# A change to a kernel

A Trainium2 kernel in Tile. Each change is traced through the code before it is run; then its result is given, and at the end why.

## The inputs

From the reference program:

~~~python
D_MODEL = 1024
BATCH = 1
SEQ = 128
DEPTH = 2
DEC_BATCH = 1
DEC_SEQ = 512
PAST_LEN = 128
GRID_W = 64
HEAD_DIM = 64
GROUP_W = D_MODEL // 4
N_HEADS_GRP = GROUP_W // HEAD_DIM
DA_SUB = HEAD_DIM // 2
CONV_K = 3
MLA_Q_RANK = 256
MLA_KV_RANK = 128
MLA_NOPE = 64
MLA_ROPE = 32
MLA_V = 64
MLA_SCALE = (MLA_NOPE + MLA_ROPE) ** -0.5
NA_WIN_H = 8
NA_WIN_W = 16
NA_COL_BLOCK = 16
NA_BAND_W = 2 * NA_WIN_W
ROPE_BASE = 10000.0
Q_BLOCK = 128
EPS = 1e-6
NEG_INF = -1e30
IN_SIZES = (GROUP_W,) * 8 + (MLA_Q_RANK, MLA_KV_RANK, MLA_ROPE, GROUP_W) + (GROUP_W,) * 4
D_IN = sum(IN_SIZES)
kernel_name = 'hybrid_parallel_groups_flow_step'
_drawn_inputs = setup_inputs
def setup_inputs(seed: int = 0) -> dict:
    key = jax.random.key(seed)
    ks = jax.random.split(key, 24)
    H = N_HEADS_GRP
    def nrm(k, shape, s):
        return jax.random.normal(k, shape, jnp.float32) * s
    return {
        'x_prompt': nrm(ks[0], (BATCH, SEQ, D_MODEL), 1.0),
        'x_sample': nrm(ks[1], (DEC_BATCH, DEC_SEQ, D_MODEL), 1.0),
        'cache_a_k': nrm(ks[2], (DEC_BATCH, DEPTH, PAST_LEN, H, HEAD_DIM), 1.0),
        'cache_a_v': nrm(ks[3], (DEC_BATCH, DEPTH, PAST_LEN, H, HEAD_DIM), 1.0),
        'cache_c_kv': nrm(ks[4], (DEC_BATCH, DEPTH, PAST_LEN, MLA_KV_RANK), 1.0),
        'cache_c_kpe': nrm(ks[5], (DEC_BATCH, DEPTH, PAST_LEN, MLA_ROPE), 1.0),
        'cache_d_k': nrm(ks[6], (DEC_BATCH, DEPTH, PAST_LEN, H, HEAD_DIM), 1.0),
        'cache_d_v': nrm(ks[7], (DEC_BATCH, DEPTH, PAST_LEN, H, HEAD_DIM), 1.0),
        'c': nrm(ks[8], (DEC_BATCH, D_MODEL), 1.0),
        'c_ctx': nrm(ks[9], (D_MODEL,), 1.0),
        'ada_w': nrm(ks[10], (DEPTH, D_MODEL, 3 * D_MODEL), 0.5 * D_MODEL ** -0.5),
        'ada_b': nrm(ks[11], (DEPTH, 3 * D_MODEL), 0.01),
        'norm_g': 1.0 + nrm(ks[12], (DEPTH, D_MODEL), 0.05),
        'w_in': nrm(ks[13], (DEPTH, D_MODEL, D_IN), D_MODEL ** -0.5),
        'da_lambda': nrm(ks[14], (DEPTH, 4, DA_SUB), 0.1),
        'da_subln_g': 1.0 + nrm(ks[15], (DEPTH, HEAD_DIM), 0.05),
        'conv_w': nrm(ks[16], (DEPTH, CONV_K, GROUP_W), CONV_K ** -0.5),
        'mla_q_norm_g': 1.0 + nrm(ks[17], (DEPTH, MLA_Q_RANK), 0.05),
        'mla_w_uq': nrm(ks[18], (DEPTH, MLA_Q_RANK, H * (MLA_NOPE + MLA_ROPE)), MLA_Q_RANK ** -0.5),
        'mla_kv_norm_g': 1.0 + nrm(ks[19], (DEPTH, MLA_KV_RANK), 0.05),
        'mla_w_ukv': nrm(ks[20], (DEPTH, MLA_KV_RANK, H * (MLA_NOPE + MLA_V)), MLA_KV_RANK ** -0.5),
        'na_rpb': nrm(ks[21], (DEPTH, H, 2 * NA_WIN_H - 1, 2 * NA_WIN_W - 1), 0.1),
        'w_out': nrm(ks[22], (DEPTH, D_MODEL, D_MODEL), D_MODEL ** -0.5),
        'final_norm_g': 1.0 + nrm(ks[23], (D_MODEL,), 0.05),
    }
def setup_inputs(seed=0):
    import zlib
    import numpy as np
    out = dict(_drawn_inputs(seed))
    spreads = {}
    factors = {'cache_a_k': 3.368,
     'cache_a_v': 3.11,
     'cache_c_kv': 8.0,
     'cache_c_kpe': 8.0,
     'cache_d_k': 6.331,
     'cache_d_v': 5.354,
     'ada_b': 4.071,
     'da_lambda': 4.115,
     'da_subln_g': 8.0,
     'mla_q_norm_g': 8.0,
     'mla_w_uq': 3.275,
     'na_rpb': 64.0}
    for name, (base, spread) in spreads.items():
        noise = np.random.default_rng([zlib.crc32(name.encode()), seed]).standard_normal(out[name].shape)
        drawn = base * np.exp(spread * noise) if base else spread * noise
        out[name] = __import__('jax').numpy.asarray(drawn.astype(out[name].dtype))
    for name, factor in factors.items():
        out[name] = (out[name] * factor).astype(out[name].dtype)
    return out
~~~

## The kernel

This version passes the check below. Parts that the changes do not touch are left out, as marked.

~~~python
# ... lines 1 to 4 stand in the diff
import concourse.tile as tile
import concourse.bacc as bacc
from concourse import mybir
from concourse._compat import with_exitstack
from concourse.bass_utils import run_bass_kernel_spmd
F32 = mybir.dt.float32
F32R = mybir.dt.float32r
AF = mybir.ActivationFunctionType
OP = mybir.AluOpType
AX = mybir.AxisListType
# ... lines 15 to 21 stand in the diff
H = 4
EPS = 1e-6
NEG = -1e30
# ... lines 25 to 29 left out
C_W = 928
BIAS_OFF = (0, 384, 896, 1408)
BIAS_W = 1792
def pieces():
    out, off = {}, 0
    for name, n, kk in TM_CHUNKS:
        out[name] = []
        for i in range(8 // kk):
            out[name].append((off, kk, n))
            off += 128 * kk * n
    for name in FM_TILES:
        out[name] = [(off, 8, 128)]
# ... lines 42 to 115 stand in the diff
    def wpiece(l, name, idx):
        off, kk, n = PIECES[name][idx]
# ... lines 118 to 128 stand in the diff
        return v(hi), v(lo)
    def ada(l, groups):
# ... lines 131 to 145 stand in the diff
            for j in range(4):
                src = pb[:, 32 * j:32 * j + 2]
                if g < 4:
                    fb = 2 * g + j // 2
                    if j % 2 == 0:
                        V.tensor_scalar(modB[:, l, fb], src, sp[:, l, fb:fb + 1], None, op0=OP.add)
# ... lines 152 to 154 left out
                else:
                    fb = 4 * (g - 4) + j
                    V.tensor_scalar(modG[:, l, fb], src, sp[:, l, 16 + fb:17 + fb], None, op0=OP.add)
    def rms_rows(xv):
        acc = t640("acc")
        for kt in range(8):
            if kt == 0:
                S.activation(acc[:, :NT], xv[:, kt], AF.Square)
            else:
                sq = t640("sq")
                S.activation(sq[:, :NT], xv[:, kt], AF.Square)
                V.tensor_add(acc[:, :NT], acc[:, :NT], sq[:, :NT])
# ... lines 167 to 173 stand in the diff
        return rstd
    def h_stage(l, xv):
        rstd = rms_rows(xv)
        for kt in range(8):
            xr = t640("xr")
            V.tensor_mul(xr[:, :NT], xv[:, kt], rstd)
# ... lines 180 to 187 stand in the diff
        a01, a23, a4 = sctile(), sctile(), mmtile()
        accs = [a01[:, 0, :n], a01[:, 1, :n], a23[:, 0, :n], a23[:, 1, :n], a4[:, :n]]
        kt = 0
        for idx, (_, kk, _) in enumerate(PIECES[name]):
            wh, wl = wpiece(l, name, idx)
# ... lines 193 to 200 left out
    def tm_seq(l, name, evac):
        w = [wpiece(l, name, p) for p in range(2)]
        for t in range(5):
            acc = mmtile()
# ... lines 205 to 211 left out
    def fm_mm(wh, wl, evac):
        for hf in range(2):
            acc = mmtile()
# ... lines 215 to 220 left out
    def rope_tile(x, t, n):
        tmp = t640("ropet")
# ... lines 223 to 231 left out
        V.tensor_add(x, x, tmp[:, :32 * n])
    def stack_t(dst, views, m):
        pt = ttile().bitcast(F32R)
        for n, v in enumerate(views):
# ... lines 236 to 248 stand in the diff
    QT = (0, 1, 2, 3, 4)
    KT = (0, 1, 2, 3, 5, 4)
    def softmax(pv, src, scale, negscale):
        mx = small(1)
        V.tensor_reduce(mx, src, AX.XY if len(src.shape) == 3 else AX.X, OP.max)
        nb = small(1)
        V.tensor_scalar(nb, mx, negscale, None, op0=OP.mult)
        sm = small(1)
# ... lines 257 to 263 stand in the diff
    def t_split(blocks):
        pt = ttile()
# ... lines 266 to 277 stand in the diff
        nq = len(plist)
        w = 128 * nq
        po = ttile()
        per = 4 // nq
        done = 0
        for g in range(0, len(kidx), per):
            ks = kidx[g:g + per]
            hi, lo = t_split([p[:, (g + a) * 128:(g + a + 1) * 128] for a in range(len(ks)) for p in plist])
            for a, k in enumerate(ks):
                PE.matmul(po[:, :w], vs[:, k], hi[:, a * w:(a + 1) * w], start=(done == 0), stop=False)
                done += 1
                PE.matmul(po[:, :w], vs[:, k], lo[:, a * w:(a + 1) * w], start=False,
                          stop=(done == len(kidx)))
        av_evac(po, dst, 0, w)
    def gate_y(b, o_sb):
        V.tensor_mul(yt[:, b], yt[:, b], o_sb)
# ... lines 294 to 345 stand in the diff
            S.activation(sq[:, :, :, 32:64], qv, AF.Copy)
            V.tensor_sub(sq[:, :, :, 64:96], qv, sq[:, :, :, 0:32].bitcast(F32))
# ... lines 348 to 355 stand in the diff
            vs = vsplit(ast[:, :, 512 + 64 * h:576 + 64 * h])
            def unit(t, lat):
                pp, sums = [], []
                sm2 = small(2)
                for m in range(2):
                    sc = sctile()
                    q = qs[0:96, m, 128 * t:128 * t + 128]
                    p = t640("p")
                    if lat:
# ... lines 365 to 367 left out
                        src, pv, w = sc[:, :, :320], p[:, :NT].rearrange("p (h c) -> p h c", h=2), NT
                    else:
                        PE.matmul(sc[:, 0, :128], q, ks[0:96, m, 640:768], start=True, stop=True)
                        src, pv, w = sc[:, 0, :128], p[:, :128], 128
# ... lines 372 to 383 left out
            if h % 2:
                sqr = t640("osq")
                S.activation(sqr[:, :NT], osb, AF.Square)
                rst = t640("orst")
                for hf in range(2):
                    c = slice(hf * 320, (hf + 1) * 320)
                    pm = mmtile()
                    PE.matmul(pm[:, :320], bones, sqr[:, c], start=True, stop=True)
                    S.activation(rst[:, c], pm[:, :320], AF.Ln, bias=epst, scale=1.0 / 64)
# ... lines 393 to 411 stand in the diff
            blocks = []
            if t < 5:
# ... lines 414 to 420 stand in the diff
            PE.matmul(pk, hi[:, 0:128], ukl, start=False, stop=False)
            PE.matmul(pk, lo[:, 0:128], ukh, start=False, stop=True)
            evac_copy(cst[:, t, 416:928], pk)
            if t < 5:
                pq = ttile()
                for k in range(2):
                    c = slice(128 + 128 * k, 256 + 128 * k)
                    PE.matmul(pq[:, :384], hi[:, c], uqh[k], start=(k == 0), stop=False)
                    PE.matmul(pq[:, :384], hi[:, c], uql[k], start=False, stop=False)
                    PE.matmul(pq[:, :384], lo[:, c], uqh[k], start=False, stop=(k == 1))
# ... lines 431 to 437 stand in the diff
                evac_copy(yt[:, b, c], acc)
            fm_mm(wh, wl, ev_z)
        ytf = yt.rearrange("p b n -> p (b n)")
        S.activation(ytf, ytf, AF.Silu)
# ... lines 442 to 455 stand in the diff
            q3 = None
# ... lines 457 to 477 stand in the diff
            vs = vsplit(cst[:, :, 480 + 128 * h:544 + 128 * h])
            def unit(t, lat):
                sc = sctile()
                p = t640("p")
                qc = slice(128 * t, 128 * t + 128)
                for dst_, kc in (((sc[:, 0, :320], slice(0, 320)), (sc[:, 1, :320], slice(320, 640)))
# ... lines 484 to 487 left out
                if lat:
                    src, pv, w = sc[:, :, :320], p[:, :NT].rearrange("p (h c) -> p h c", h=2), NT
                else:
                    src, pv, w = sc[:, 0, :128], p[:, :128], 128
                s = softmax(pv, src, scc, -scc)
                r = small(1)
                V.reciprocal(r, s)
                V.tensor_scalar(p[:, :w], p[:, :w], r, None, op0=OP.mult)
                return p
            for qp in range(2):
                pl = [unit(2 * qp + a, True) for a in range(2)]
                av(vs, pl, (0, 1, 2, 3, 5), osb[hb:hb + 64, qp * 256:(qp + 1) * 256])
# ... lines 500 to 529 stand in the diff
                n = kc[1] - kc[0]
                qc = slice(128 * q, 128 * q + 128)
                PE.matmul(sc[:, 0, n0:n0 + n], qs[:, 0, qc], ks[:, 0, kc[0]:kc[1]], start=True, stop=False)
                PE.matmul(sc[:, 0, n0:n0 + n], qs[0:64, 1, qc], ks[0:64, 0, kc[0]:kc[1]],
# ... lines 534 to 536 left out
            for j in range(4):
                sc = sctile()
# ... lines 539 to 542 left out
                mx, nb, sm, r = small(1), small(1), small(1), small(1)
# ... lines 544 to 551 left out
            first = True
            for group in (((5, (0, 1, 2, 3)),), ((1, (0, 1, 2)),), ((2, (1, 2, 3)),),
# ... lines 554 to 556 left out
                hi, lo = t_split(blocks)
# ... lines 558 to 579 left out
        for f in range(2):
# ... lines 581 to 608 left out
            def ev_b(hf, c, acc):
                V.tensor_mul(cv_[:, c], acc, cv_[:, c])
            fm_mm(wh, wl, ev_b)
            gate_y(2 + f, cv_[:, :NT])
        if l == 0:
# ... lines 614 to 641 stand in the diff
    c[0:64, 128:192] = 1.0
    c[64:128, 192:256] = 1.0
    inv = (1.0 / (10000.0 ** (np.arange(0, 16, 2, dtype=np.float32) / np.float32(16)))).astype(np.float32)
    t = np.arange(LAT)
    ar = (t % ROWS).astype(np.float32)[:, None] * inv
    ac = (t // ROWS).astype(np.float32)[:, None] * inv
# ... lines 648 to 652 left out
def bias_layout(rpb):
# ... lines 654 to 658 left out
    for j, (lo, hi) in enumerate(((0, 256), (0, 384), (128, 512), (256, 512))):
        key = np.arange(lo, hi)
# ... lines 661 to 676 left out
    cv = np.stack([f["c"][0], f["c_ctx"]], axis=1)
# ... lines 678 to 683 left out
    sm = np.zeros((L, 128, 64), np.float32)
# ... lines 685 to 695 left out
    sizes = (256,) * 8 + (256, 128, 32, 256) + (256,) * 4
# ... lines 697 to 709 left out
        kt = 0
# ... lines 711 to 715 left out
    uq = f["mla_w_uq"].reshape(L, 2, 128, H, 96)
    uq = np.concatenate([uq[..., :64].reshape(L, 2, 128, 256), uq[..., 64:].reshape(L, 2, 128, 128)], axis=-1)
# ... lines 718 to 725 left out
    ins = {k: nc.dram_tensor(k, v.shape, F32, kind="ExternalInput").ap() for k, v in a.items()}
    shapes = {"yt": (8, 128, NT), "sak": (L, 128, 256), "sav": (L, 128, 256), "sckv": (L, 128, 128),
              "skpe": (L, 128, 32), "sdk": (L, 128, 256), "sdv": (L, 128, 256)}
    outs = {k: nc.dram_tensor(k, s, F32, kind="ExternalOutput").ap() for k, s in shapes.items()}
# ... lines 730 to 740 left out
~~~

## The check

Each version is built for the chip and then run in the instruction-level simulator with its race detector on. The run must end, and the outputs must be finite and agree with the reference within bounds. A version can fail by a data race, a semaphore race, a deadlock, NaN or inf, wrong values, a read of memory that it has not written, or a refusal by the build. The simulator fills memory that was never written with NaN and refuses most reads of bytes that still belong to an earlier tile. Tile gives a tile its slot at its first write; tiles of one tag take their slots in the order in which the code first writes them, while other ready work may be reordered; a deadlock over slots is found when the kernel is built.

## Change 1, to the kernel above

~~~diff
--- before.py
+++ after.py
@@ -1,4 +1,5 @@
 import math
+import re
 from contextlib import ExitStack
 import numpy as np
 import concourse.bass as bass
@@ -15,7 +16,8 @@
 PSUM = bass.MemoryType.PSUM
 DRAM = bass.MemoryType.DRAM
 L = 2
-TCKW = dict(schedule_with_timeline_sim=True)
+TCKW = {}
+DBG = 0
 D = 1024
 NT = 640
 LAT = 512
@@ -42,74 +44,322 @@
         off += 128 * 8 * 128
     return out, off
 PIECES, W_TOTAL = pieces()
+class View:
+    def __init__(self, root, chain, p, idx):
+        self.root, self.chain, self.p, self.idx = root, chain, p, idx
+    @property
+    def shape(self):
+        return (self.p[1] - self.p[0],) + self.idx.shape
+    def _then(self, step, p, idx):
+        return View(self.root, self.chain + (step,), p, idx)
+    def __getitem__(self, key):
+        k = key if isinstance(key, tuple) else (key,)
+        a = k[0]
+        p0, p1 = self.p
+        if isinstance(a, int):
+            p, idx = (p0 + a, p0 + a + 1), self.idx
+        else:
+            lo, hi, _ = a.indices(p1 - p0)
+            p, idx = (p0 + lo, p0 + hi), self.idx[k[1:]]
+        return self._then(("get", key), p, idx)
+    def rearrange(self, pattern, **sizes):
+        left, right = (re.findall(r"\([^)]*\)|\S+", x) for x in pattern.split("->"))
+        idx = self.idx
+        if left[0] == right[0]:
+            left, right = left[1:], right[1:]
+            dims = []
+            for token, n in zip(left, idx.shape):
+                names = token.strip("()").split()
+                known = [sizes.get(x) for x in names]
+                rest = n
+                for x in known:
+                    rest = rest // x if x else rest
+                dims += [(x, y or rest) for x, y in zip(names, known)]
+            order = [x for token in right for x in token.strip("()").split()]
+            names = [x for x, _ in dims]
+            idx = idx.reshape([y for _, y in dims]).transpose([names.index(x) for x in order])
+            size = dict(dims)
+            idx = idx.reshape([math.prod(size[x] for x in t.strip("()").split()) for t in right])
+        return self._then(("rearrange", pattern, sizes), self.p, idx)
+    def to_broadcast(self, shape):
+        return self._then(("broadcast", shape), self.p, np.broadcast_to(self.idx, tuple(shape)[1:]))
+    def bitcast(self, dtype):
+        return self._then(("bitcast", dtype), self.p, self.idx)
+    @property
+    def dtype(self):
+        return next((s[1] for s in reversed(self.chain) if s[0] == "bitcast"), self.root.dtype)
+    def box(self):
+        lo, hi = int(self.idx.min()), int(self.idx.max()) + 1
+        if self.root.space == "psum":
+            return (0, 128, lo // 512 * 512, -(-hi // 512) * 512)
+        return (*self.p, lo, hi)
+    def real(self):
+        ap = self.root.tile
+        for step in self.chain:
+            if step[0] == "get":
+                ap = ap[step[1]]
+            elif step[0] == "rearrange":
+                ap = ap.rearrange(step[1], **step[2])
+            elif step[0] == "broadcast":
+                ap = ap.to_broadcast(step[1])
+            else:
+                ap = ap.bitcast(step[1])
+        return ap
+class Planned(View):
+    def __init__(self, shape, dtype, tag, bufs, space):
+        self._dtype, self.tag, self.bufs, self.space = dtype, tag, bufs, space
+        self.full = tuple(shape)
+        n = math.prod(shape[1:])
+        super().__init__(self, (), (0, shape[0]), np.arange(n, dtype=np.int32).reshape(shape[1:]))
+        self.tile, self.left, self.ops, self.writes, self.reads = None, 0, [], [], []
+    @property
+    def dtype(self):
+        return self._dtype
+class Op:
+    __slots__ = ("n", "calls", "deps", "order", "prio", "cost", "tiles", "start", "end", "left",
+                 "users", "allocs", "engine")
+class Plan:
+    SAME, CROSS = 60, 200
+    def __init__(self):
+        self.ops, self.tags, self.offset = [], {}, 0
+    def tile(self, shape, dtype, name="t", tag=None, bufs=1, space="sbuf"):
+        t = Planned(shape, dtype, tag or name, bufs, space)
+        self.tags.setdefault(t.tag, []).append(t)
+        return t
+    def engine(self, *names):
+        plan = self
+        class Proxy:
+            def __getattr__(self, method):
+                return lambda *a, **k: plan.add({e: (method, a, k) for e in names})
+        return Proxy()
+    def add(self, calls):
+        op = Op()
+        op.n, op.calls, op.prio = len(self.ops), calls, len(self.ops) + self.offset
+        op.cost = {e: self.price(e, *c) for e, c in calls.items()}
+        method, args, kw = next(iter(calls.values()))
+        outs = [args[0]] + ([kw["accum_out"]] if kw.get("accum_out") is not None else [])
+        ins = [x for x in (*args[1:], *kw.values()) if isinstance(x, View) and x is not kw.get("accum_out")]
+        deps, tiles = set(), []
+        for v in ins:
+            if isinstance(v, View):
+                b = v.box()
+                deps.update(o for o, x in v.root.writes if _meet(b, x))
+        for v in outs:
+            if isinstance(v, View):
+                b = v.box()
+                r = v.root
+                deps.update(o for o, x in r.writes if _meet(b, x))
+                deps.update(o for o, x in r.reads if _meet(b, x))
+        for v in outs:
+            if isinstance(v, View):
+                b = v.box()
+                r = v.root
+                r.writes = [w for w in r.writes if not _inside(w[1], b)] + [(op.n, b)]
+                r.reads = [w for w in r.reads if not _inside(w[1], b)]
+                tiles.append(r)
+        for v in ins:
+            v.root.reads.append((op.n, v.box()))
+            tiles.append(v.root)
+        op.tiles = list(dict.fromkeys(tiles))
+        for t in op.tiles:
+            t.ops.append(op.n)
+        op.deps, op.order, op.allocs = deps, set(), []
+        self.ops.append(op)
+    @staticmethod
+    def price(engine, method, args, kw):
+        size = lambda v: v.idx.size if isinstance(v, View) else 1
+        views = [x for x in (*args, *kw.values()) if isinstance(x, View)]
+        psum = any(v.root.space == "psum" for v in views)
+        n = max(size(v) for v in views)
+        if engine == "PE":
+            if method == "transpose":
+                return 56 if args[1].dtype == F32R else 107
+            m, n = size(args[1]), size(args[2])
+            if args[1].dtype == F32R:
+                return max(n / 2.4, 107 * m / 128)
+            return n * 0.7 if m <= 32 else max(4 * n / 2.4, 214)
+        if engine == "ACT":
+            n = size(args[1])
+            aps = sum(isinstance(kw.get(x), View) for x in ("bias", "scale"))
+            return n / 1.2 + (51 if psum else 93) + 93 * aps + (93 if kw.get("accum_out") is not None else 0)
+        if engine == "DVE":
+            if method == "reciprocal":
+                return 8.3 * n + 70
+            fast = method in ("tensor_copy", "tensor_scalar", "memset") and not psum
+            return n * (0.52 if fast else 1.04) + 70
+        if engine == "SP":
+            return 60
+        return 2.2 * n + 100
+    def link(self):
+        for ts in self.tags.values():
+            ts.sort(key=lambda t: t.ops[0])
+            for k, t in enumerate(ts):
+                first = self.ops[t.ops[0]]
+                for n in t.ops[1:]:
+                    self.ops[n].order.add(first.n)
+                first.allocs.append(t)
+                t.left = len(t.ops)
+                if k:
+                    first.order.add(ts[k - 1].ops[0])
+        for op in self.ops:
+            op.deps.discard(op.n)
+            op.order.discard(op.n)
+            op.order -= op.deps
+    def schedule(self):
+        self.link()
+        ops = self.ops
+        engines = sorted({e for o in ops for e in o.calls})
+        ready = {e: [] for e in engines}
+        free = dict.fromkeys(engines, 0.0)
+        slots = {tag: [0.0] * ts[0].bufs for tag, ts in self.tags.items()}
+        waiting = []
+        dma = 0.0
+        for o in ops:
+            o.users, o.left, o.engine = [], len(o.deps) + len(o.order), None
+        for o in ops:
+            for d in o.deps:
+                ops[d].users.append(o)
+            for d in o.order:
+                ops[d].users.append(o)
+        def push(o):
+            if any(not slots[t.tag] for t in o.allocs):
+                waiting.append(o)
+                return
+            r0 = max([min(slots[t.tag]) for t in o.allocs] + [ops[d].start for d in o.order] + [0.0])
+            for e in o.calls:
+                r = r0 + (self.CROSS if o.allocs and r0 else 0.0)
+                for d in o.deps:
+                    x = ops[d]
+                    lag = 0 if e == "PE" and x.engine == "PE" else self.SAME if x.engine == e else self.CROSS
+                    r = max(r, x.end + lag)
+                ready[e].append((r, o))
+        for o in ops:
+            if not o.left:
+                push(o)
+        out = []
+        while len(out) < len(ops):
+            best = None
+            for e in engines:
+                if ready[e]:
+                    t0 = free[e]
+                    r, o = min(ready[e], key=lambda w: (max(w[0], t0), w[1].prio))
+                    if best is None or max(r, t0) < best[0]:
+                        best = (max(r, t0), e, o)
+            if not best:
+                print(len(out),len(ops))
+                for w in waiting: print('wait',w.n,next(iter(w.calls.values()))[0],[(t.tag,len(slots[t.tag])) for t in w.allocs])
+                nd=sorted([o for o in ops if o.left and o.engine is None],key=lambda o:o.n)[:3]
+                for w in nd: print(w.n,next(iter(w.calls.values()))[0],w.left,[ (d,ops[d].engine) for d in w.deps if not ops[d].engine],[(d) for d in w.order if not ops[d].engine])
+                for tag,ts in self.tags.items():
+                    if not slots[tag] and ts[-1].left==len(ts[-1].ops) : print(tag,[(k,t.left,[n for n in t.ops if not ops[n].engine][:4]) for k,t in enumerate(ts) if 0<t.left<len(t.ops)])
+            assert best, "no instruction can be issued"
+            start, e, o = best
+            for x in o.calls:
+                ready[x] = [w for w in ready[x] if w[1] is not o]
+            o.engine, o.start = e, start
+            free[e] = start + o.cost[e]
+            o.end = free[e]
+            if e == "SP":
+                v = next(x for x in o.calls[e][1] if isinstance(x, View))
+                took = (v.p[1] - v.p[0]) * v.idx.size * 4 / 300.0
+                dma = max(dma, start + 600) + max(took, 450)
+                o.end = dma + 1500
+            out.append(o)
+            for t in o.allocs:
+                slots[t.tag].remove(min(slots[t.tag]))
+            for u in o.users:
+                u.left -= 1
+                if not u.left:
+                    push(u)
+            for t in o.tiles:
+                t.left -= 1
+                if not t.left:
+                    slots[t.tag].append(max(ops[n].end for n in t.ops))
+                    again, waiting[:] = waiting[:], []
+                    for w in again:
+                        push(w)
+        self.makespan = max(o.end for o in ops)
+        return out
+    def emit(self, engines, pools):
+        live = {}
+        for op in self.schedule():
+            for t in op.tiles:
+                if t.tile is None:
+                    t.tile = pools[t.space].tile(list(t.full), t.dtype, name=t.tag, tag=t.tag, bufs=t.bufs)
+            method, args, kw = op.calls[op.engine]
+            if DBG: print('E',op.n,op.engine,method,round(op.start),round(op.end),[(t.tag,id(t)%9973) for t in op.tiles],[(t.tag,id(t)%9973) for t in op.allocs])
+            fix = lambda x: x.real() if isinstance(x, View) else x
+            getattr(engines[op.engine], method)(*[fix(x) for x in args], **{k: fix(x) for k, x in kw.items()})
+def _meet(a, b):
+    return a[0] < b[1] and b[0] < a[1] and a[2] < b[3] and b[2] < a[3]
+def _inside(a, b):
+    return b[0] <= a[0] and a[1] <= b[1] and b[2] <= a[2] and a[3] <= b[3]
 @with_exitstack
 def body(ctx: ExitStack, tc: tile.TileContext, i, o):
     nc = tc.nc
-    V, S, G, PE = nc.vector, nc.scalar, nc.gpsimd, nc.tensor
-    cp = ctx.enter_context(tc.tile_pool(name="cp", bufs=1))
-    wk = ctx.enter_context(tc.tile_pool(name="wk", bufs=2))
-    ps = ctx.enter_context(tc.tile_pool(name="ps", bufs=2, space=PSUM))
-    dr = ctx.enter_context(tc.tile_pool(name="dr", bufs=1, space=DRAM))
+    pools = {"sbuf": ctx.enter_context(tc.tile_pool(name="sb", bufs=1)),
+             "psum": ctx.enter_context(tc.tile_pool(name="ps", bufs=1, space=PSUM)),
+             "dram": ctx.enter_context(tc.tile_pool(name="dr", bufs=1, space=DRAM))}
+    R = Plan()
+    V, S, PE, SP, EV = R.engine("DVE"), R.engine("ACT"), R.engine("PE"), R.engine("SP"), None
     def mmtile():
-        return ps.tile([128, 512], F32, name="mm", tag="mm")
+        return R.tile([128, 512], F32, tag="mm", bufs=2, space="psum")
     def ttile():
-        return ps.tile([128, 512], F32, name="pt", tag="pt")
+        return R.tile([128, 512], F32, tag="pt", bufs=2, space="psum")
     def sctile():
-        return ps.tile([128, 2, 512], F32, name="sc", tag="sc")
+        return R.tile([128, 2, 512], F32, tag="sc", bufs=2, space="psum")
     def t640(name):
-        return wk.tile([128, 660], F32, name=name, tag="t640", bufs=6)
-    small_n = [0]
+        return R.tile([128, 660], F32, tag="t640", bufs=6)
     def small(n):
-        small_n[0] += 1
-        return wk.tile([128, n], F32, name="sm", tag=f"sm{n}", bufs=6)
-    ident = cp.tile([128, 128], F32, name="ident")
-    nc.sync.dma_start(ident, i["consts"][:, 0:128])
-    ones = cp.tile([128, 128], F32, name="ones")
+        return R.tile([128, n], F32, tag=f"sm{n}", bufs=6)
+    ident = R.tile([128, 128], F32, name="ident")
+    SP.dma_start(ident, i["consts"][:, 0:128])
+    ones = R.tile([128, 128], F32, name="ones")
     V.memset(ones, 1.0)
-    bones = cp.tile([128, 128], F32, name="bones")
-    nc.sync.dma_start(bones, i["consts"][:, 128:256])
-    rope = cp.tile([128, 4, 64], F32, name="rope")
-    nc.sync.dma_start(rope, i["consts"][:, 256:512].rearrange("p (t c) -> p t c", t=4))
-    identr = cp.tile([128, 128], F32R, name="identr")
+    bones = R.tile([128, 128], F32, name="bones")
+    SP.dma_start(bones, i["consts"][:, 128:256])
+    rope = R.tile([128, 4, 64], F32, name="rope")
+    SP.dma_start(rope, i["consts"][:, 256:512].rearrange("p (t c) -> p t c", t=4))
+    identr = R.tile([128, 128], F32R, name="identr")
     V.tensor_copy(identr, ident)
-    sp = cp.tile([128, L, 64], F32, name="sp")
-    nc.sync.dma_start(sp, i["small"].rearrange("l p c -> p l c"))
-    fg = cp.tile([128, 8], F32, name="fg")
-    nc.sync.dma_start(fg, i["finalg"])
-    kvg = cp.tile([128, L, 128], F32, name="kvg")
-    nc.sync.dma_start(kvg, i["kvg"].rearrange("l c -> (l c)").partition_broadcast(128)
+    sp = R.tile([128, L, 64], F32, name="sp")
+    SP.dma_start(sp, i["small"].rearrange("l p c -> p l c"))
+    fg = R.tile([128, 8], F32, name="fg")
+    SP.dma_start(fg, i["finalg"])
+    kvg = R.tile([128, L, 128], F32, name="kvg")
+    SP.dma_start(kvg, i["kvg"].rearrange("l c -> (l c)").partition_broadcast(128)
                       .rearrange("p (l c) -> p l c", l=L))
-    epst = cp.tile([128, 1], F32, name="epst")
+    epst = R.tile([128, 1], F32, name="epst")
     V.memset(epst, EPS)
-    lamt = cp.tile([128, L, 4, 32], F32, name="lamt")
-    nc.sync.dma_start(lamt, i["lam"].rearrange("l a c -> (l a c)").partition_broadcast(128)
+    lamt = R.tile([128, L, 4, 32], F32, name="lamt")
+    SP.dma_start(lamt, i["lam"].rearrange("l a c -> (l a c)").partition_broadcast(128)
                       .rearrange("p (l a c) -> p l a c", l=L, a=4))
-    cs = cp.tile([128, 8, 32], F32, name="cs")
+    cs = R.tile([128, 8, 32], F32, name="cs")
     V.memset(cs, 0.0)
-    cv = cp.tile([128, 8, 2], F32, name="cv")
-    nc.sync.dma_start(cv, i["cvec"])
+    cv = R.tile([128, 8, 2], F32, name="cv")
+    SP.dma_start(cv, i["cvec"])
     S.activation(cs[:, :, 0:2], cv, AF.Silu)
-    neglam = cp.tile([128, L], F32, name="neglam")
-    lprod = cp.tile([128, L, 2, 32], F32, name="lprod")
-    lsum = cp.tile([128, L, 2], F32, name="lsum")
+    neglam = R.tile([128, L], F32, name="neglam")
+    lprod = R.tile([128, L, 2, 32], F32, name="lprod")
+    lsum = R.tile([128, L, 2], F32, name="lsum")
     for l in range(L):
         V.tensor_mul(lprod[:, l], lamt[:, l, 0:4:2, :], lamt[:, l, 1:4:2, :])
     V.tensor_reduce(lsum, lprod, AX.X, OP.add)
     S.activation(lsum, lsum, AF.Exp)
     V.tensor_sub(neglam, lsum[:, :, 1], lsum[:, :, 0])
-    ga = cp.tile([128, L], F32, name="ga")
+    ga = R.tile([128, L], F32, name="ga")
     for l in range(L):
         li = 0.8 - 0.6 * math.exp(-0.3 * l)
         V.tensor_scalar(neglam[:, l:l + 1], neglam[:, l:l + 1], -li, None, op0=OP.add)
         V.tensor_scalar(ga[:, l:l + 1], sp[:, l, 32:33], 1.0 - li, None, op0=OP.mult)
-    modA = cp.tile([128, L, 8, 2], F32, name="modA")
-    modB = cp.tile([128, L, 8, 2], F32, name="modB")
-    modG = cp.tile([128, L, 8, 2], F32, name="modG")
-    b1 = cp.tile([128, L, 8], F32, name="b1")
+    modA = R.tile([128, L, 8, 2], F32, name="modA")
+    modB = R.tile([128, L, 8, 2], F32, name="modB")
+    modG = R.tile([128, L, 8, 2], F32, name="modG")
+    b1 = R.tile([128, L, 8], F32, name="b1")
     V.tensor_scalar(b1, sp[:, :, 8:16], 1.0, None, op0=OP.add)
     hh = [None] * 8
     hl = [None] * 8
-    xdram = dr.tile([8, 128, NT], F32, name="xdram")
+    xdram = R.tile([8, 128, NT], F32, name="xdram", space="dram")
     def split(hi, lo, src, bits):
         S.activation(hi, src, AF.Copy)
         V.tensor_sub(lo, src, bits(hi))
@@ -118,11 +368,11 @@
         src = i["win"][l, off:off + 128 * kk * n].rearrange("(p c) -> p c", p=128)
         return wsplit(src, kk, n)
     def wsplit(src, kk, n):
-        raw = wk.tile([128, 1024], F32, name="wraw", tag="wraw", bufs=2)
-        hi = wk.tile([128, 1024], F32R, name="whi", tag="whi", bufs=2)
-        lo = wk.tile([128, 1024], F32R, name="wlo", tag="wlo", bufs=2)
+        raw = R.tile([128, 1024], F32, name="wraw", tag="wraw", bufs=2)
+        hi = R.tile([128, 1024], F32R, name="whi", tag="whi", bufs=2)
+        lo = R.tile([128, 1024], F32R, name="wlo", tag="wlo", bufs=2)
         m = kk * n
-        nc.sync.dma_start(raw[:, :m], src)
+        SP.dma_start(raw[:, :m], src)
         S.activation(hi[:, :m], raw[:, :m], AF.Copy)
         V.tensor_sub(lo[:, :m], raw[:, :m], hi[:, :m].bitcast(F32))
         v = lambda t: t[:, :m].rearrange("p (k n) -> p k n", k=kk)
@@ -131,15 +381,15 @@
         for g in groups:
             pa = ttile()
             for pc in range(4):
-                raw = wk.tile([128, 1024], F32, name="wraw", tag="wraw", bufs=2)
-                nc.sync.dma_start(raw, i["adaw"][l, g, pc].rearrange("p a b -> p (a b)"))
+                raw = R.tile([128, 1024], F32, name="wraw", tag="wraw", bufs=2)
+                SP.dma_start(raw, i["adaw"][l, g, pc].rearrange("p a b -> p (a b)"))
                 for kk in range(2):
                     kt = 2 * pc + kk
                     for j in range(4):
                         PE.matmul(pa[32 * j:32 * j + 32, 0:128], cs[:, kt, :],
                                   raw[:, kk * 512 + j * 128:kk * 512 + (j + 1) * 128],
                                   start=(kt == 0), stop=(kt == 7))
-            sb = wk.tile([128, 128], F32, name="adasb", bufs=1)
+            sb = R.tile([128, 128], F32, name="adasb", bufs=1)
             S.activation(sb, pa[:, 0:128], AF.Copy)
             pb = ttile()
             PE.transpose(pb[:, 0:128], sb, ident)
@@ -167,7 +417,7 @@
         pst = sctile()
         for hf in range(2):
             PE.matmul(pst[:, hf, :320], ones, acc[:, hf * 320:(hf + 1) * 320], start=True, stop=True)
-        rstd = wk.tile([128, NT], F32, name="rstd", bufs=1)
+        rstd = R.tile([128, NT], F32, name="rstd", bufs=1)
         rv = rstd.rearrange("p (h c) -> p h c", h=2)
         S.activation(rv, pst[:, :, :320], AF.Ln, bias=epst, scale=1.0 / D)
         S.activation(rstd, rstd, AF.Exp, scale=-0.5)
@@ -180,8 +430,8 @@
             for s, c0, c1 in ((0, 0, LAT), (1, LAT, NT)):
                 S.activation(xr[:, c0:c1], xr[:, c0:c1], AF.Identity,
                              bias=modB[:, l, kt, s:s + 1], scale=modA[:, l, kt, s:s + 1])
-            hh[kt] = cp.tile([128, NT], F32R, name="hh", tag=f"hh{kt}")
-            hl[kt] = cp.tile([128, NT], F32R, name="hl", tag=f"hl{kt}")
+            hh[kt] = R.tile([128, NT], F32R, name="hh", tag=f"hh{kt}")
+            hl[kt] = R.tile([128, NT], F32R, name="hl", tag=f"hl{kt}")
             split(hh[kt], hl[kt], xr[:, :NT], lambda t: t.bitcast(F32))
     def tm_chunk(l, name):
         n = PIECES[name][0][2]
@@ -236,13 +486,9 @@
             PE.transpose(pt[:m, n * 128:(n + 1) * 128], v, identr)
         w = 128 * len(views)
         return pt[:m, :w].bitcast(F32)
-    ev = [0]
-    def evac_copy(dst, src):
-        ev[0] += 1
-        if ev[0] % 2:
-            S.activation(dst, src, AF.Copy)
-        else:
-            V.tensor_copy(dst, src)
+    def evac_copy(dst, src, scale=1.0):
+        R.add({"ACT": ("activation", (dst, src, AF.Copy), {"scale": scale}),
+               "DVE": ("tensor_scalar", (dst, src, scale, None), {"op0": OP.mult})})
     def build_stack(dst, view, m, tiles):
         evac_copy(dst[:m, 0:512], stack_t(dst, [view(t) for t in tiles[:4]], m))
         evac_copy(dst[:m, 512:128 * len(tiles)], stack_t(dst, [view(t) for t in tiles[4:]], m))
@@ -257,7 +503,7 @@
         S.activation(pv, src, AF.Exp, bias=nb, scale=scale, accum_out=sm)
         return sm
     def vsplit(src):
-        vs = wk.tile([128, 6, 128], F32R, name="vs", tag="vs", bufs=2)
+        vs = R.tile([128, 6, 128], F32R, name="vs", tag="vs", bufs=2)
         S.activation(vs[:, :, 0:64], src, AF.Copy)
         V.tensor_sub(vs[:, :, 64:128], src, vs[:, :, 0:64].bitcast(F32))
         return vs
@@ -266,12 +512,12 @@
         for n, b in enumerate(blocks):
             PE.transpose(pt[:, n * 128:(n + 1) * 128], b, ident)
         w = 128 * len(blocks)
-        hi = wk.tile([128, 512], F32R, name="thi", tag="thi", bufs=3)
-        lo = wk.tile([128, 512], F32R, name="tlo", tag="tlo", bufs=3)
+        hi = R.tile([128, 512], F32R, name="thi", tag="thi", bufs=3)
+        lo = R.tile([128, 512], F32R, name="tlo", tag="tlo", bufs=3)
         split(hi[:, :w], lo[:, :w], pt[:, :w], lambda t: t.bitcast(F32))
         return hi, lo
     def av_evac(po, dst, hb, n):
-        tmp = wk.tile([64, 512], F32, name="avt", tag="avt", bufs=1)
+        tmp = R.tile([64, 512], F32, name="avt", tag="avt", bufs=1)
         S.activation(tmp[:, :n], po[64:128, :n], AF.Copy)
         V.tensor_add(dst, po[0:64, :n], tmp[:, :n])
     def av(vs, plist, kidx, dst):
@@ -294,52 +540,52 @@
     x_cur = None
     for l in range(L):
         if l == 0:
-            cst = cp.tile([128, 6 * C_W], F32, name="cst", tag="cst")
+            cst = R.tile([128, 6 * C_W], F32, name="cst", tag="cst")
             x_cur = cst[:, :8 * NT].rearrange("p (k n) -> p k n", k=8)
             for kt in range(8):
-                nc.sync.dma_start(x_cur[:, kt], i["xt"][kt])
+                SP.dma_start(x_cur[:, kt], i["xt"][kt])
             ada(0, range(4))
         h_stage(l, x_cur)
         xsrc = i["xt"] if l == 0 else xdram
-        ast = cp.tile([128, 6, 768], F32, name="ast", tag="adst")
-        nc.sync.dma_start(ast[:, 5, 256:512], i["cak"][l])
-        nc.sync.dma_start(ast[:, 5, 512:768], i["cav"][l])
+        ast = R.tile([128, 6, 768], F32, name="ast", tag="adst")
+        SP.dma_start(ast[:, 5, 256:512], i["cak"][l])
+        SP.dma_start(ast[:, 5, 512:768], i["cav"][l])
         accs = tm_chunk(l, "a")
         for t in range(5):
             evac_copy(ast[:, t, 0:512], accs[t])
         for t in range(4):
             rope_tile(ast[:, t, 0:512], t, 16)
-        nc.sync.dma_start(o["sak"][l], ast[:, 4, 256:512])
+        SP.dma_start(o["sak"][l], ast[:, 4, 256:512])
         accs = tm_chunk(l, "av")
         for t in range(5):
             evac_copy(ast[:, t, 512:768], accs[t])
-        nc.sync.dma_start(o["sav"][l], ast[:, 4, 512:768])
-        cstt = cp.tile([128, 6 * C_W], F32, name="cst", tag="cst")
+        SP.dma_start(o["sav"][l], ast[:, 4, 512:768])
+        cstt = R.tile([128, 6 * C_W], F32, name="cst", tag="cst")
         cst = cstt.rearrange("p (t c) -> p t c", t=6)
         R0 = 416
-        nc.sync.dma_start(cst[:, 5, R0 + 256:R0 + 384], i["cckv"][l])
-        nc.sync.dma_start(cst[:, 5, 384:416], i["ckpe"][l])
+        SP.dma_start(cst[:, 5, R0 + 256:R0 + 384], i["cckv"][l])
+        SP.dma_start(cst[:, 5, 384:416], i["ckpe"][l])
         accs = tm_chunk(l, "c")
-        ss = wk.tile([128, 2, 5], F32, name="css", bufs=1)
+        ss = R.tile([128, 2, 5], F32, name="css", bufs=1)
         junk = t640("junk")
         for t in range(5):
             S.activation(junk[:, 0:256], accs[t][:, 0:256], AF.Square, accum_out=ss[:, 0, t:t + 1])
             S.activation(junk[:, 256:384], accs[t][:, 256:384], AF.Square, accum_out=ss[:, 1, t:t + 1])
             V.tensor_copy(cst[:, t, R0:R0 + 384], accs[t][:, 0:384])
             V.tensor_copy(cst[:, t, 384:416], accs[t][:, 384:416])
-        rs = wk.tile([128, 2, 5], F32, name="crs", bufs=1)
+        rs = R.tile([128, 2, 5], F32, name="crs", bufs=1)
         S.activation(rs[:, 0], ss[:, 0], AF.Ln, bias=epst, scale=1.0 / 256)
         S.activation(rs[:, 1], ss[:, 1], AF.Ln, bias=epst, scale=1.0 / 128)
         S.activation(rs, rs, AF.Exp, scale=-0.5)
-        nc.sync.dma_start(o["skpe"][l], cst[:, 4, 384:416])
+        SP.dma_start(o["skpe"][l], cst[:, 4, 384:416])
         sca = 32 ** -0.5
         oa = []
         for h in range(H):
             hb = 64 * (h % 2)
             if h % 2 == 0:
-                osb = wk.tile([128, NT], F32, name="osb", tag="osb", bufs=2)
-            sq = wk.tile([128, 5, 2, 96], F32R, name="sq", tag="sqt", bufs=1)
-            sk = wk.tile([128, 6, 2, 96], F32R, name="sk", tag="skt", bufs=1)
+                osb = R.tile([128, NT], F32, name="osb", tag="osb", bufs=2)
+            sq = R.tile([128, 5, 2, 96], F32R, name="sq", tag="sqt", bufs=1)
+            sk = R.tile([128, 6, 2, 96], F32R, name="sk", tag="skt", bufs=1)
             qv = ast[:, 0:5, 64 * h:64 * h + 64].rearrange("p t (m c) -> p t m c", m=2)
             kv = ast[:, 0:6, 256 + 64 * h:320 + 64 * h].rearrange("p t (m c) -> p t m c", m=2)
             S.activation(sq[:, :, :, 0:32], qv, AF.Copy)
@@ -348,8 +594,8 @@
             S.activation(sk[:, :, :, 0:32], kv, AF.Copy)
             S.activation(sk[:, :, :, 64:96], kv, AF.Copy)
             V.tensor_sub(sk[:, :, :, 32:64], kv, sk[:, :, :, 0:32].bitcast(F32))
-            qs = wk.tile([128, 2, NT], F32R, name="qs", tag="qs", bufs=2)
-            ks = wk.tile([128, 2, 768], F32R, name="ks", tag="ks", bufs=2)
+            qs = R.tile([128, 2, NT], F32R, name="qs", tag="qs", bufs=2)
+            ks = R.tile([128, 2, 768], F32R, name="ks", tag="ks", bufs=2)
             for m in range(2):
                 build_stack(qs[:, m], lambda t: sq[:, t, m], 96, QT)
                 build_stack(ks[:, m], lambda t: sk[:, t, m], 96, KT)
@@ -393,19 +639,19 @@
                 S.activation(rst[:, :NT], rst[:, :NT], AF.Exp, scale=-0.5)
                 V.scalar_tensor_tensor(osb, osb, ga[:, l:l + 1], rst[:, :NT], op0=OP.mult, op1=OP.mult)
                 oa.append(osb)
-        craw = wk.tile([128, 1024], F32, name="wraw", tag="wraw", bufs=2)
-        nc.sync.dma_start(craw[:, 0:768], i["wuq"][l])
-        uq = wk.tile([128, 2, 2, 384], F32R, name="uq", tag="bias", bufs=1)
+        craw = R.tile([128, 1024], F32, name="wraw", tag="wraw", bufs=2)
+        SP.dma_start(craw[:, 0:768], i["wuq"][l])
+        uq = R.tile([128, 2, 2, 384], F32R, name="uq", tag="bias", bufs=1)
         uqh = [uq[:, 0, k] for k in range(2)]
         uql = [uq[:, 1, k] for k in range(2)]
         for k in range(2):
             v = craw[:, k * 384:(k + 1) * 384]
             V.tensor_scalar(v, v, sp[:, l, 40 + k:41 + k], None, op0=OP.mult)
             split(uqh[k], uql[k], v, lambda t: t.bitcast(F32))
-        craw = wk.tile([128, 1024], F32, name="wraw", tag="wraw", bufs=2)
-        nc.sync.dma_start(craw[:, 0:512], i["wukv"][l])
-        ukh = wk.tile([128, 512], F32R, name="ukh", tag="q3", bufs=2)
-        ukl = wk.tile([128, 512], F32R, name="ukl", tag="q3", bufs=2)
+        craw = R.tile([128, 1024], F32, name="wraw", tag="wraw", bufs=2)
+        SP.dma_start(craw[:, 0:512], i["wukv"][l])
+        ukh = R.tile([128, 512], F32R, name="ukh", tag="q3", bufs=2)
+        ukl = R.tile([128, 512], F32R, name="ukl", tag="q3", bufs=2)
         split(ukh, ukl, craw[:, 0:512], lambda t: t.bitcast(F32))
         for t in range(6):
             ckv = cst[:, t, R0 + 256:R0 + 384]
@@ -414,7 +660,7 @@
                 V.scalar_tensor_tensor(ckv, ckv, rs[:, 1, t:t + 1], kvg[:, l], op0=OP.mult, op1=OP.mult)
                 blocks = [cst[:, t, R0:R0 + 128], cst[:, t, R0 + 128:R0 + 256]]
             if t == 4:
-                nc.sync.dma_start(o["sckv"][l], ckv)
+                SP.dma_start(o["sckv"][l], ckv)
             hi, lo = t_split([ckv] + blocks)
             pk = ttile()
             PE.matmul(pk, hi[:, 0:128], ukh, start=True, stop=False)
@@ -431,7 +677,7 @@
                 V.tensor_scalar(cst[:, t, 0:384], pq[:, :384], rs[:, 0, t:t + 1], None, op0=OP.mult)
         for t in range(4):
             rope_tile(cst[:, t, 256:416], t, 5)
-        yt = cp.tile([128, 8, NT], F32, name="yt", tag="yt")
+        yt = R.tile([128, 8, NT], F32, name="yt", tag="yt")
         for b, name in enumerate(FM_TILES[:8]):
             wh, wl = wpiece(l, name, 0)
             def ev_z(hf, c, acc, b=b):
@@ -442,14 +688,14 @@
         gate_y(0, oa[0])
         gate_y(1, oa[1])
         def head_qk(qv, kv, qpv):
-            sq = wk.tile([128, 5, 288], F32R, name="sq", tag="sqt", bufs=1)
-            sk = wk.tile([128, 6, 128], F32R, name="sk", tag="skt", bufs=1)
+            sq = R.tile([128, 5, 288], F32R, name="sq", tag="sqt", bufs=1)
+            sk = R.tile([128, 6, 128], F32R, name="sk", tag="skt", bufs=1)
             dup = lambda v, n: v[:, :, None, :].to_broadcast([128, 5, 2, n])
             S.activation(sq[:, :, 0:128].rearrange("p t (d c) -> p t d c", d=2), dup(qv, 64), AF.Copy)
             V.tensor_sub(sq[:, :, 128:192], qv, sq[:, :, 0:64].bitcast(F32))
             split(sk[:, :, 0:64], sk[:, :, 64:128], kv, lambda t: t.bitcast(F32))
-            qs = wk.tile([128, 2, NT], F32R, name="qs", tag="qs", bufs=2)
-            ks = wk.tile([128, 2, 768], F32R, name="ks", tag="ks", bufs=2)
+            qs = R.tile([128, 2, NT], F32R, name="qs", tag="qs", bufs=2)
+            ks = R.tile([128, 2, 768], F32R, name="ks", tag="ks", bufs=2)
             build_stack(qs[:, 0], lambda t: sq[:, t, 0:128], 128, QT)
             build_stack(qs[:, 1], lambda t: sq[:, t, 128:192], 64, QT)
             build_stack(ks[:, 0], lambda t: sk[:, t], 128, KT)
@@ -457,21 +703,21 @@
             if qpv is not None:
                 S.activation(sq[:, :, 192:256].rearrange("p t (d c) -> p t d c", d=2), dup(qpv, 32), AF.Copy)
                 V.tensor_sub(sq[:, :, 256:288], qpv, sq[:, :, 192:224].bitcast(F32))
-                q3 = wk.tile([128, NT], F32R, name="q3", tag="q3", bufs=2)
+                q3 = R.tile([128, NT], F32R, name="q3", tag="q3", bufs=2)
                 build_stack(q3, lambda t: sq[:, t, 192:288], 96, QT)
             return qs, ks, q3
         pe = cst[:, :, 384:416]
-        sk = wk.tile([128, 6, 96], F32R, name="skp", tag="skt", bufs=1)
+        sk = R.tile([128, 6, 96], F32R, name="skp", tag="skt", bufs=1)
         S.activation(sk[:, :, 0:32], pe, AF.Copy)
         S.activation(sk[:, :, 64:96], pe, AF.Copy)
         V.tensor_sub(sk[:, :, 32:64], pe, sk[:, :, 0:32].bitcast(F32))
-        k3 = wk.tile([128, 768], F32R, name="k3", tag="k3", bufs=1)
+        k3 = R.tile([128, 768], F32R, name="k3", tag="k3", bufs=1)
         build_stack(k3, lambda t: sk[:, t], 96, KT)
         scc = 96 ** -0.5
         for h in range(H):
             hb = 64 * (h % 2)
             if h % 2 == 0:
-                osb = wk.tile([128, NT], F32, name="osb", tag="osb", bufs=2)
+                osb = R.tile([128, NT], F32, name="osb", tag="osb", bufs=2)
             qs, ks, q3 = head_qk(cst[:, 0:5, 64 * h:64 * h + 64],
                                  cst[:, :, 416 + 128 * h:480 + 128 * h],
                                  cst[:, 0:5, 256 + 32 * h:288 + 32 * h])
@@ -500,30 +746,26 @@
             av(vs, [unit(4, False)], (4,), osb[hb:hb + 64, LAT:NT])
             if h % 2:
                 gate_y(4 + h // 2, osb)
-        dst = cp.tile([128, 6, 768], F32, name="dst", tag="adst")
-        nc.sync.dma_start(dst[:, 5, 256:512], i["cdk"][l])
-        nc.sync.dma_start(dst[:, 5, 512:768], i["cdv"][l])
+        dst = R.tile([128, 6, 768], F32, name="dst", tag="adst")
+        SP.dma_start(dst[:, 5, 256:512], i["cdk"][l])
+        SP.dma_start(dst[:, 5, 512:768], i["cdv"][l])
         def ev_d(c0, scale):
             def f(t, acc):
-                ev[0] += 1
-                if ev[0] % 2:
-                    S.activation(dst[:, t, c0:c0 + 256], acc, AF.Copy, scale=scale)
-                else:
-                    V.tensor_scalar(dst[:, t, c0:c0 + 256], acc, scale, None, op0=OP.mult)
+                evac_copy(dst[:, t, c0:c0 + 256], acc, scale)
             return f
         tm_seq(l, "dq", ev_d(0, 0.125))
         tm_seq(l, "dk", ev_d(256, 1.0))
-        nc.sync.dma_start(o["sdk"][l], dst[:, 4, 256:512])
+        SP.dma_start(o["sdk"][l], dst[:, 4, 256:512])
         tm_seq(l, "dv", ev_d(512, 1.0))
-        nc.sync.dma_start(o["sdv"][l], dst[:, 4, 512:768])
+        SP.dma_start(o["sdv"][l], dst[:, 4, 512:768])
         JK = (((0, 256), (512, 640)), ((0, 384), (512, 640)), ((128, 640),), ((256, 640),))
         JT = ((0, 1, 5), (0, 1, 2, 5), (1, 2, 3, 5), (2, 3, 5))
         for h in range(H):
             hb = 64 * (h % 2)
             if h % 2 == 0:
-                osb = wk.tile([128, NT], F32, name="osb", tag="osb", bufs=2)
-            bt = wk.tile([128, BIAS_W], F32, name="bt", tag="bias", bufs=1)
-            nc.sync.dma_start(bt, i["bias"][l, h])
+                osb = R.tile([128, NT], F32, name="osb", tag="osb", bufs=2)
+            bt = R.tile([128, BIAS_W], F32, name="bt", tag="bias", bufs=1)
+            SP.dma_start(bt, i["bias"][l, h])
             qs, ks, _ = head_qk(dst[:, 0:5, 64 * h:64 * h + 64], dst[:, :, 256 + 64 * h:320 + 64 * h], None)
             vs = vsplit(dst[:, :, 512 + 64 * h:576 + 64 * h])
             def scores(sc, q, kc, n0):
@@ -614,28 +856,30 @@
             ada(0, (4, 5))
             ada(1, range(6))
         for b in range(8):
-            hh[b] = cp.tile([128, NT], F32R, name="yh", tag=f"hh{b}")
-            hl[b] = cp.tile([128, NT], F32R, name="yl", tag=f"hl{b}")
+            hh[b] = R.tile([128, NT], F32R, name="yh", tag=f"hh{b}")
+            hl[b] = R.tile([128, NT], F32R, name="yl", tag=f"hl{b}")
             split(hh[b], hl[b], yt[:, b], lambda t: t.bitcast(F32))
-        cstt = cp.tile([128, 6 * C_W], F32, name="cst", tag="cst")
+        cstt = R.tile([128, 6 * C_W], F32, name="cst", tag="cst")
         xn = cstt[:, :8 * NT].rearrange("p (k n) -> p k n", k=8)
         for fb in range(8):
             wh, wl = wsplit(i["wout"][l, fb].rearrange("p a b -> p (a b)"), 8, 128)
             xo = t640("xo")
-            nc.sync.dma_start(xo[:, :NT], xsrc[fb])
+            SP.dma_start(xo[:, :NT], xsrc[fb])
             def ev_o(hf, c, acc, fb=fb):
                 for s, c0, c1 in (((0, 0, 320),) if hf == 0 else ((0, 320, LAT), (1, LAT, NT))):
                     V.scalar_tensor_tensor(xn[:, fb, c0:c1], acc[:, c0 - hf * 320:c1 - hf * 320],
                                            modG[:, l, fb, s:s + 1], xo[:, c0:c1], op0=OP.mult, op1=OP.add)
             fm_mm(wh, wl, ev_o)
             if l == 0:
-                nc.sync.dma_start(xdram[fb], xn[:, fb])
+                SP.dma_start(xdram[fb], xn[:, fb])
         x_cur = xn
     rstd = rms_rows(x_cur)
     for kt in range(8):
         yo = t640("yo")
         V.scalar_tensor_tensor(yo[:, :NT], x_cur[:, kt], fg[:, kt:kt + 1], rstd, op0=OP.mult, op1=OP.mult)
-        nc.sync.dma_start(o["yt"][kt], yo[:, :NT])
+        SP.dma_start(o["yt"][kt], yo[:, :NT])
+    with tc.manual_schedule():
+        R.emit({"DVE": nc.vector, "ACT": nc.scalar, "PE": nc.tensor, "SP": nc.sync}, pools)
 def const_table():
     c = np.zeros((128, 512), np.float32)
     c[:, 0:128] = np.eye(128, dtype=np.float32)
~~~

### Trace

1. Hunks in order.
- `import re`; `TCKW = {}`, `DBG = 0`.
- New `View`, `Planned`, `Op`, `Plan`: instructions are recorded, list-scheduled with slot counts per tag, then emitted.
- Pools `cp`, `wk` merge into `sb`; `ps` and `dr` stay; bufs are passed per tile. PSUM tags `mm`, `pt`, `sc` get `bufs=2`.
- Every `tile` becomes `R.tile`, every `nc.sync.dma_start` becomes `SP.dma_start`; shapes, tags and bufs unchanged.
- `G` is dropped; `EV = None`.
- `evac_copy` goes to ACT or DVE by planner choice, with `scale`; `ev_d` uses it.
- `xdram` becomes `Planned` in space `"dram"`.
- The end: `R.emit` inside `tc.manual_schedule()`.

2. Space. PSUM: `mm` 2 banks, `pt` 2, `sc` 2×2 = 8 of 8. Each SBUF tag keeps its count: old `cp` tiles had 1, old `wk` tiles printed in the diff carry explicit bufs. Tags with mixed shapes (`sqt`, `skt`, `bias`, `q3`) are still sized to their largest tile. No growth.

3. What decides the values? The emitted order becomes the program order from which Tile derives its waits. A dependency missing from `Plan.add` would therefore give a reordered program, synchronised but wrong. The recording is tested next.

4. Outputs and inputs in `add`. `outs = [args[0]] + accum_out`; every printed call passes the destination first. `ins` takes Views from `args[1:]` and keywords, so `bias=nb`, `scale=modA[...]` and pointer scalars count. In-place `V.tensor_add(acc, acc, sq)`: RAW and WAW on earlier writes, then reads inside the box are dropped and this op's read is appended. Dropped readers are already in this op's `deps`, and later writers meet this op's write box. Transitivity holds.

5. Boxes. `box()` is min to max+1 of the flat index, so strided views are over-covered for `_meet`. The suspicion: `_inside` uses the same over-cover to delete records. Take `sq` [5,2,96]: the write `0:32` has box [0,896), `32:64` has [32,928), `64:96` has [64,960). Deleted records always meet the new box, so the deleting op depends on them; any later access meeting a deleted box also meets the deleter's. Ordering is kept through the chain, only more serial.

6. Partial cover. `vs[:, :, 0:64]` box [0,704) and `64:128` box [64,768): the matmul reading `vs[:, k]` meets both for k=0 ([0,128)) and k=5 ([640,768)). Both writers are waited on.

7. PSUM groups. For space `psum` the box is whole 512-column banks on all 128 partitions, so matmuls into one bank chain by WAW in source order. In `ada`, the order kt=0: j=0..3 with `start=True`, then kt=1..7, is preserved; the four outputs sit in distinct quadrants, whose zero regions the Trainium skill's PSUM page treats as independent. `sc[:, 0, :320]` gives [0,512), `sc[:, 1, :320]` gives [512,1024); the softmax source `sc[:, :, :320]` spans 0..831, rounded to [0,1024). `accs` in `tm_chunk` use five separate banks. Two readers of one bank (`S.activation(junk..., accs[t])`, `V.tensor_copy(..., accs[t])`) have no planner edge; the cross-engine bank serialisation is Tile's, applied to the real tiles at emit.

8. `xdram`. Shape (8,128,640): p=(0,8), idx (128,640). `xdram[fb]` takes the `isinstance(a, int)` branch: p=(fb,fb+1), all 81920 indices. The store for fb=0 and the layer-1 load `xsrc[0]` meet; fb=7 likewise. In layer 0 `xsrc` is a plain AP, excluded from `ins`. Stores to `o[...]` have non-View destinations, each written once; their source reads are recorded, so `ckv` scaling precedes the `sckv` store, and the later `pk` copy over `cst[:, 4, 416:928]` waits for it.

9. View arithmetic. `rearrange("p (h c) -> p h c", h=2)` on 640: known [2,None], rest 320. `yt` `"p b n -> p (b n)"`: dims 8, 640, merged to 5120. `v[:, :, None, :]` gives key tail `(:, None, :)`, shape (5,1,64), broadcast to (5,2,64). `lamt[:, l, 0:4:2, :]` slices natively. `src.shape` in `softmax` is (128,2,320), length 3. `bitcast` F32 to F32R keeps element size. `Planned.dtype` returns `_dtype`; `View.dtype` falls back to `root.dtype`. `_then` builds a plain `View`, so the constructor matches.

10. `evac_copy` operands. ACT: Copy with float `scale`, the form old `ev_d` had. DVE: `tensor_scalar` with one PSUM input, mult by 1.0, exact in fp32. New combination: in `build_stack` the destination is F32R, formerly written on DVE by `tensor_copy`. It is a 4-byte SBUF output, and `V.tensor_sub(lo, ...)` is DVE arithmetic into F32R already. The stacked values are hi/lo parts already rounded to F32R, so either engine should keep them; on F32R output of `tensor_scalar` specifically the Trainium skill does not say.

11. Slots. `link` sorts each tag by first op and orders first ops; later ops follow `first`. A slot returns only once all of a tile's ops are in `out`, so in the emitted list every user of the previous holder precedes the new first write. Can `push` promise one free slot twice? Tile k's first op is pushed only after tile k−1's first op was issued and its slot removed, since `slots.remove` precedes the `users` loop. One candidate per tag at a time. In `split`, `hi` and `lo` have different first ops.

12. Can the planner stall? Source order with first-write allocation has to fit. `wraw` bufs 2: each dies after its split or matmuls. `tm_seq` holds two `whi`/`wlo`: exactly 2. `q3`: `ukh`, `ukl` die before the heads. `pt` in `av`: `po` is first written after `t_split`'s `pt` is consumed; then `po` plus one `pt` is 2. `cst`: the new `cstt` DMA waits until `h_stage` has read `x_cur`. Greedy run-ahead is bounded because allocation within a tag follows source order, so an earlier tile is never displaced by a later one. The `t640` and `sm1` peaks in lines 372–383 and 539–579 are left out.

13. Unused or removed names. A tile with no ops would break `t.ops[0]`; the printed tiles all have users: `small(1)` results in `softmax`, `ks`, `junk`. Users of `sm2`, of `mx, nb, sm, r`, and any use of `G` lie in left-out lines (`rope_tile` 223–231 among them). No printed line names `G`, `cp`, `wk` or `ev` any more. The removed blocks carried no explicit waits.

14. Weighing. No printed line yields a certain fault. Possible ones: a builder refusal (`G` in unseen code, `manual_schedule`, F32R `tensor_scalar`), a slot stall, a missed edge. The riskiest new access is the reordered read of PSUM and staging tiles; it is closed by `deps.update(o for o, x in v.root.writes if _meet(b, x))` with the bank-wide box, and slot reuse by `if any(not slots[t.tag] for t in o.allocs)`. The version is expected to pass.

Verdict before the run: it passes the check (chance of passing: 66 in 100).

### Result

The version passed the check.

## Why change 1 passed

A near version deadlocked:

~~~text
DeadlockException: Deadlock detected!
Tile t_113 (needed by I-114, InstDMACopy from kernel.py::288) is waiting for a slot of tag 'cst' of pool 'sb' (bufs=1); all of that tag's slots are held by t_89.
Tile t_197 (needed by I-198, InstTensorTensor from kernel.py::288) is waiting for a slot of tag 't640' of pool 'sb' (bufs=6); all of that tag's slots are held by t_103, t_189, t_195, t_85, t_93, t_98.
If the tiles on a line above must be live at the same time, raise bufs= for their tag or give some of them another tag.
  line 970, in kernel: with tile.TileContext(nc, **TCKW) as tc:
~~~

From that version to this one:

~~~diff
--- before.py
+++ after.py
@@ -18,4 +18,5 @@
 L = 2
 TCKW = {}
+DBG = 0
 D = 1024
 NT = 640
@@ -195,4 +196,6 @@
             for k, t in enumerate(ts):
                 first = self.ops[t.ops[0]]
+                for n in t.ops[1:]:
+                    self.ops[n].order.add(first.n)
                 first.allocs.append(t)
                 t.left = len(t.ops)
@@ -283,6 +286,7 @@
             for t in op.tiles:
                 if t.tile is None:
-                    t.tile = pools[t.space].tile(list(t.full), t.dtype, name="t", tag=t.tag, bufs=t.bufs)
+                    t.tile = pools[t.space].tile(list(t.full), t.dtype, name=t.tag, tag=t.tag, bufs=t.bufs)
             method, args, kw = op.calls[op.engine]
+            if DBG: print('E',op.n,op.engine,method,round(op.start),round(op.end),[(t.tag,id(t)%9973) for t in op.tiles],[(t.tag,id(t)%9973) for t in op.allocs])
             fix = lambda x: x.real() if isinstance(x, View) else x
             getattr(engines[op.engine], method)(*[fix(x) for x in args], **{k: fix(x) for k, x in kw.items()})
~~~

The easiest place to break was slot accounting. `schedule` charges a slot only at a tile's first recorded op, through `allocs`, while `emit` creates the real tile at whichever op comes out first, and Tile gives the slot at the first write. A later write to a disjoint box has no data edge to that first op. The cache load into `cst[:, 5, 384:416]` (flat 5024 to 5056) does not meet the first write `cst[:, 5, R0 + 256:R0 + 384]` (5312 to 5440), so no recorded edge holds it back.

The loop `for n in t.ops[1:]: self.ops[n].order.add(first.n)` closes this: no op of a tile is emitted before the op that waited for a free slot. The rule comes from the code and from Tile's slot rule. The old kernel recorded in source order, so every user of the earlier holder came first.

Without the loop the build deadlocked. I-114, a DMA, needed t_113 of tag `cst` (bufs=1) while t_89 held it. The only DMAs into a later `cst` tile are the `cckv` and `ckpe` loads, and the `cckv` load waits for the slot, so this is the `ckpe` load, emitted before `h_stage` finished with `x_cur`. I-198 waited on `t640` with all six slots held; the message does not say which writes took them. No program resulted, so nothing reached a chip. Behaviour of this version on a chip: not run.

The trace in hindsight. Step 11 decided it: "later ops follow `first`" is the loop that the near version lacked, though the step did not test what happens without it. Step 14 is false in one point: it says that `if any(not slots[t.tag] for t in o.allocs)` closes slot reuse, but the near version had that line and deadlocked, because the test covers only a tile's first recorded op.

Step 12 rested on left-out lines for the `t640` and `sm1` peaks, step 13 for `G` and for tiles without users, and step 10 guessed at `tensor_scalar` into F32R. The pass settles, for build and simulator, that the planner does not stall, that no removed name is evaluated, that `manual_schedule` is accepted and that values agree. Step 14 ranked PSUM and staging reads as the riskiest access; the near run points at early writes into a tile that has no slot yet.

To carry over. When a change adds its own scheduler with slot counts ahead of Tile, check that every write to a tile, including one to a disjoint region with no data edge, is ordered after the op at which the planner charges the slot.
